# A change to a kernel

A Trainium2 kernel in raw Bass. Each change is traced through the code before it is run; then its result is given, and at the end why.

## The inputs

From the reference program:

~~~python
D_MODEL = 1024
BATCH = 1
SEQ = 512
DEPTH = 2
DEC_BATCH = 8
DEC_SEQ = 1
PAST_LEN = 512
PAGE_SIZE = 128
D_MIX = D_MODEL
ATTN_WIDTH = D_MIX // 2
CONV_CH = D_MIX - ATTN_WIDTH
HEAD_DIM = 64
N_HEADS = ATTN_WIDTH // (2 * HEAD_DIM)
N_SUB = 2 * N_HEADS
V_DIM = 2 * HEAD_DIM
ROT_DIM = HEAD_DIM // 4
ROPE_THETA = 500000.0
CONV_W = 31
CONV_BUF = CONV_W - 1
N_GROUPS = 4
EXP_PER_GROUP = 4
N_EXPERTS = N_GROUPS * EXP_PER_GROUP
TOP_K = 2
D_EXPERT = D_MODEL // 2
Q_BLOCK = 128
EPS = 1e-6
D_IN = 3 * ATTN_WIDTH + 2 * CONV_CH
kernel_name = 'hymba_diffattn_conformer_hiermoe_step'
_drawn_inputs = setup_inputs
def setup_inputs(seed: int = 0) -> dict:
    key = jax.random.key(seed)
    ks = jax.random.split(key, 32)
    f = jnp.float32
    n_pages = PAST_LEN // PAGE_SIZE
    n_phys = (DEC_BATCH * n_pages * 5) // 4
    nrm = lambda k, shape, s: jax.random.normal(k, shape, f) * s
    perm = jax.random.permutation(ks[5], n_phys)[:DEC_BATCH * n_pages]
    return {
        'x_prompt': nrm(ks[0], (BATCH, SEQ, D_MODEL), 1.0),
        'x_sample': nrm(ks[1], (DEC_BATCH, DEC_SEQ, D_MODEL), 1.0),
        'cache_k': nrm(ks[2], (DEPTH, n_phys, PAGE_SIZE, N_SUB, HEAD_DIM), 1.0),
        'cache_v': nrm(ks[3], (DEPTH, n_phys, PAGE_SIZE, N_HEADS, V_DIM), 1.0),
        'state_conv': nrm(ks[4], (DEPTH, DEC_BATCH, CONV_BUF, CONV_CH), 0.5),
        'page_table': perm.reshape(DEC_BATCH, n_pages).astype(jnp.int32),
        'norm1_g': 1.0 + nrm(ks[6], (DEPTH, D_MODEL), 0.02),
        'w_in': nrm(ks[7], (DEPTH, D_MODEL, D_IN), D_MODEL ** -0.5),
        'q_norm_g': 1.0 + nrm(ks[8], (DEPTH, HEAD_DIM), 0.02),
        'k_norm_g': 1.0 + nrm(ks[9], (DEPTH, HEAD_DIM), 0.02),
        'lam_q1': nrm(ks[10], (DEPTH, HEAD_DIM), 0.1),
        'lam_k1': nrm(ks[11], (DEPTH, HEAD_DIM), 0.1),
        'lam_q2': nrm(ks[12], (DEPTH, HEAD_DIM), 0.1),
        'lam_k2': nrm(ks[13], (DEPTH, HEAD_DIM), 0.1),
        'subln_g': 1.0 + nrm(ks[14], (DEPTH, V_DIM), 0.02),
        'conv_w': nrm(ks[15], (DEPTH, CONV_W, CONV_CH), CONV_W ** -0.5),
        'conv_b': nrm(ks[16], (DEPTH, CONV_CH), 0.02),
        'conv_ln_g': 1.0 + nrm(ks[17], (DEPTH, CONV_CH), 0.02),
        'conv_ln_b': nrm(ks[18], (DEPTH, CONV_CH), 0.02),
        'w_out': nrm(ks[19], (DEPTH, D_MIX, D_MODEL), D_MIX ** -0.5),
        'norm2_g': 1.0 + nrm(ks[20], (DEPTH, D_MODEL), 0.02),
        'w_router_group': nrm(ks[21], (DEPTH, D_MODEL, N_GROUPS), D_MODEL ** -0.5),
        'w_router_expert': nrm(ks[22], (DEPTH, D_MODEL, N_EXPERTS), D_MODEL ** -0.5),
        'w_gate': nrm(ks[23], (DEPTH, N_EXPERTS, D_MODEL, D_EXPERT), D_MODEL ** -0.5),
        'w_up': nrm(ks[24], (DEPTH, N_EXPERTS, D_MODEL, D_EXPERT), D_MODEL ** -0.5),
        'w_down': nrm(ks[25], (DEPTH, N_EXPERTS, D_EXPERT, D_MODEL), D_EXPERT ** -0.5),
    }
def setup_inputs(seed=0):
    import zlib
    import numpy as np
    out = dict(_drawn_inputs(seed))
    spreads = {}
    factors = {'subln_g': 15.433,
     'conv_ln_g': 7.567,
     'conv_ln_b': 16.23,
     'q_norm_g': 4.775,
     'lam_q1': 2.728,
     'lam_k1': 3.981,
     'norm2_g': 7.205}
    for name, (base, spread) in spreads.items():
        noise = np.random.default_rng([zlib.crc32(name.encode()), seed]).standard_normal(out[name].shape)
        drawn = base * np.exp(spread * noise) if base else spread * noise
        out[name] = __import__('jax').numpy.asarray(drawn.astype(out[name].dtype))
    for name, factor in factors.items():
        out[name] = (out[name] * factor).astype(out[name].dtype)
    return out
~~~

## The kernel

This version passes the check below. Parts that the changes do not touch are left out, as marked.

~~~python
import math
from contextlib import ExitStack
import numpy as np
import concourse.bass as bass
from concourse import mybir
ALU = mybir.AluOpType
ACT = mybir.ActivationFunctionType
AX = mybir.AxisListType.X
F32 = mybir.dt.float32
BF16 = mybir.dt.bfloat16
I32 = mybir.dt.int32
U32 = mybir.dt.uint32
P = 128
D = 1024
KC = D // P
SEQ, DEC = 512, 8
TOK = SEQ + DEC
TILES = SEQ // P + 1
SAMPLE = TILES - 1
DEPTH = 2
HEADS, SUBS, HD, VD = 4, 8, 64, 128
AW = 512
# ... lines 23 to 25 left out
TAPS = 31
BUF = TAPS - 1
TAPS_STEP = 15
CH = 4
GROUPS, EPG, EXPERTS = 4, 4, 16
# ... lines 31 to 34 left out
ROT = 8
THETA = 500000.0
RSQRT_SEED = 0x5F3759DF
SLOTS = 6
# ... lines 39 to 43 left out
FIXED = 2
# ... lines 45 to 49 left out
PAY = 10
# ... lines 51 to 58 left out
    one, two, out = 0, SINGLES, []
# ... lines 60 to 77 left out
    at, out = 0, {}
    for name, width in (("ident", P), ("before", P), ("ones", P), ("causal", P), ("iota", P),
                        ("cos", TILES * ROT), ("sin", TILES * ROT), ("own_seq", DEC * SUBS),
                        ("row_seq", DEC), ("pair", DEC * HEADS), ("even", 1), ("odd", 1), ("in_seq", 4), ("fold", 32),
                        ("pad_row", 1), ("valid", TILES), ("expert_of", EXPERTS * SPILL_J),
                        ("spill_j", EXPERTS * SPILL_J), ("spill_no", MAX_SPILL),
                        ("tile_pay", TILES * 3), ("eps", 1), ("tie", EXPERTS), ("rank_at", EXPERTS), ("shift", EXPERTS), ("upper", 1), ("lower_pad", 1),
# ... lines 85 to 88 left out
def const_table():
    where, width = const_layout()
# ... lines 91 to 151 left out
def hybrid_step(nc, a, o, x_rows, xn_rows):
# ... lines 153 to 165 left out
    with ExitStack() as ctx:
        def sb(name, shape, dt=F32):
            return ctx.enter_context(nc.sbuf_tensor(name, shape, dt))
        def sem(name):
            return ctx.enter_context(nc.semaphore(name))
        x = sb("x", [P, TILES, D])
        feat = sb("feat", [P, KC, TOK])
        ring = sb("ring", [P, SLOTS, KC * AW])
        w_last = sb("w_last", [P, KC * AW])
        v_rows = sb("v_rows", [P, TILES, AW])
        qk_t = sb("qk_t", [P, 2, HEADS, AW])
        u_t = sb("u_t", [P, CH, BUF + SEQ])
        conv = sb("conv", [P, CH, TOK])
        probs = sb("probs", [P, 4, AW])
        const = sb("const", [P, const_width])
        def cs(name, rows=P):
            at, width = where[name]
            return const[0:rows, at:at + width]
        ident = cs("ident")
        ones = cs("ones")
# ... lines 186 to 191 left out
        qk_rows = ring[:, 4, 0:4 * AW].rearrange("p (b s n) -> p b s n", b=2, s=2)
        qk_sq = ring[:, 4, 4 * AW:6 * AW].rearrange("p (s n) -> p s n", s=2)
        state = qk_t[0:4 * BUF, :, :, :].rearrange("p a h n -> p (a h) n")[:, 2:4, :]
        state_w = v_rows[0:4 * BUF, 3, :]
        conv_w_rows = v_rows[0:TAPS, 1, :]
        u_last = qk_t[0:BUF, 0, 0, :]
        u_new = qk_t[0:DEC, 0, 1, :]
        qk_new = qk_t[0:DEC, 0, 2, :]
        o_rows = u_t[:, 0, BUF:]
# ... lines 201 to 207 stand in the diff
        xe = qk_flat[:, 0:2 * D].rearrange("p (s n) -> p s n", s=2)
        ye = qk_flat[:, 2 * D:4 * D].rearrange("p (s n) -> p s n", s=2)
        xe_t = probs_flat.rearrange("p (s c n) -> p s c n", s=2, n=P)
# ... lines 211 to 215 left out
        conv_flat = conv[:, :, :].rearrange("p c n -> p (c n)")
        vec_rows = probs[0:32, 2, 0:P]
        lam_vec = probs[:, 2, P:P + 4 * HD].rearrange("p (s n) -> p s n", n=HD)
# ... lines 219 to 221 left out
        head_rows = sb("head_rows", [P, 2, HD])
        lam_rows = sb("lam_rows", [P, 2])
        conv_w = sb("conv_w", [P, CH, TAPS])
        w_route = sb("w_route", [P, KC, GROUPS + EXPERTS])
        u_smp = sb("u_smp", [P, CH, DEC])
# ... lines 227 to 234 left out
        rope = ring[:, 4, 6 * AW:7 * AW].rearrange("p (s n) -> p s n", s=4)
        mx = sb("mx", [P, 2, 2])
        zs = sb("zs", [P, 2, 2])
        rz = sb("rz", [P, 2, 2, HEADS])
        sn = sb("sn", [DEC, SUBS])
        sn_x = sb("sn_x", [DEC, DEC * SUBS])
# ... lines 241 to 267 left out
        pair_bank = [ctx.enter_context(nc.psum_tensor(f"pair{i}", [P, 2, 512], F32)) for i in range(2)]
        bank = [pair_bank[i // 2][:, i % 2, :] for i in range(4)]
# ... lines 270 to 304 left out
        smp_ok = sem("smp_ok")
# ... lines 306 to 308 left out
        ut_ok = sem("ut_ok")
# ... lines 310 to 314 left out
        qk_free = sem("qk_free")
        qk_ok = sem("qk_ok")
# ... lines 317 to 319 left out
        qkt_ok = sem("qkt_ok")
# ... lines 321 to 332 left out
        dec_in = sem("dec_in")
# ... lines 334 to 345 left out
        conv_ok = sem("conv_ok")
# ... lines 347 to 350 left out
        std_ok = sem("std_ok")
# ... lines 352 to 398 left out
        order = [SAMPLE] + list(range(SAMPLE))
        rows_of = [P] * SAMPLE + [DEC]
        items = [(qt, h) for qt in range(SAMPLE) for h in range(HEADS)]
        def cols(t):
            return slice(t * P, t * P + rows_of[t])
        def halves_of(u):
            return [slice(0, HALF), slice(HALF, P)] if u in PAIRED else [slice(0, P)]
        def adds_before(l, u):
            return 16 * (1 + l * EXPERTS + places_of(u)[0])
# ... lines 408 to 413 stand in the diff
        def load_heads(eng, l):
            eng.dma_start(head_rows[:, :, :].rearrange("p s n -> p (s n)"),
                          a["heads"][l:l + 1, 0:2 * HD].to_broadcast([P, 2 * HD])).then_inc(heads_in, 16)
            eng.dma_start(lam_vec.rearrange("p s n -> p (s n)"),
                          a["heads"][l:l + 1, 2 * HD:].to_broadcast([P, 4 * HD])).then_inc(heads_in, 16)
            eng.dma_start(lam_rows[:, :], a["lam_init"][l:l + 1].to_broadcast([P, 2])).then_inc(heads_in, 16)
        def load_state(eng, l):
# ... lines 421 to 423 left out
            for j in range(4):
                eng.dma_start(state_w[j * BUF:(j + 1) * BUF, :], a["conv_w"][l, 0:BUF, :]).then_inc(state_in, 16)
# ... lines 426 to 429 left out
        def _(sp):
            def unit(weights, s, load, l):
                dst = slots[s].rearrange("p (c n) -> p c n", n=weights.shape[3])
# ... lines 433 to 450 left out
            for l in range(DEPTH):
# ... lines 452 to 475 left out
                def query(b, half):
                    sp.dma_start(q_rep[:, half, :], q_scr[bass.ds(b, 1)].to_broadcast([P, AW])).then_inc(q_in[half], 16)
# ... lines 478 to 494 left out
                sp.dma_start(w_last[:, :].rearrange("p (c n) -> p c n", n=D),
                             w_out[bass.ds(l, 1), :, 4:KC, :].rearrange("a p c n -> p (a c) n")).then_inc(last_in, 16)
# ... lines 497 to 555 left out
            sp.dma_start(o["y_prompt"].rearrange("b s d -> (b s) d"), x_rows[0:SEQ, :]).then_inc(final_out, 16)
            sp.dma_start(o["y_sample"].rearrange("b s d -> (b s) d"), x_rows[SEQ:TOK, :]).then_inc(final_out, 16)
# ... lines 558 to 563 left out
        def _(pe):
            def turn(dst, src, rows):
                return pe.transpose(dst, src, ident[0:rows, 0:rows])
# ... lines 567 to 570 left out
            with pe.Fori(0, DEPTH) as l:
# ... lines 572 to 591 left out
                for c in range(CH):
                    if c >= 2:
                        pe.wait_ge(u_ok, l * CH + c - 1)
# ... lines 595 to 609 left out
                pe.matmul(bank[7][0:1, 0:1], ones[:, 0:1], ones[:, 0:1], start=True, stop=True).then_inc(su_ps, 1)
# ... lines 611 to 623 left out
                def qkv(i, ks=range(KC)):
                    t = order[i]
                    if i < 2:
                        pe.wait_ge(u_ok, l * CH + 3 + i)
                    if i >= 2:
                        pe.wait_ge(qk_free, l * TILES + i - 1)
                    if i >= 1:
                        pe.wait_ge(v_ok, l * TILES + i)
                    dst = (bank[2 * (i % 2)], bank[2 * (i % 2) + 1], bank[4])
                    for k in ks:
                        for j in range(3):
                            if i == 0 and k == 0:
                                pe.wait_ge(slot_in[j], l * 16 * loads_of(j) + 16)
                            mm = pe.matmul(dst[j][rows_at(t, j), :], feat[:, k, cols(t)],
                                           ring[:, j, k * AW:(k + 1) * AW], start=(k == 0), stop=(k == KC - 1))
                            if i == TILES - 1 and k == KC - 1:
                                mm.then_inc(slot_used[j], 1)
                    if ks[-1] < KC - 1:
                        return
                    if i == TILES - 1:
                        pe.wait_ge(qkt_ok, l * SAMPLE + 2)
                        mm = pe.matmul(bank[6][0:1, 0:1], ones[:, 0:1], ones[:, 0:1], start=True, stop=True)
                    mm.then_inc(qkv_ps, 1)
                def turn_qk(i):
                    pe.wait_ge(qk_ok, l * TILES + i + 1)
                    if i >= 2:
# ... lines 650 to 659 stand in the diff
                        mm = turn(bank[6][0:DEC, c * P:(c + 1) * P], u_smp[:, c, :], P)
                    mm.then_inc(ut_ps, 1)
                qkv(0)
# ... lines 663 to 706 stand in the diff
                    pe.wait_ge(a_ok, l * 16 + n + 1)
                    if n >= 1:
                        pe.wait_ge(at_ok, l * 16 + n)
                    if n == 0:
                        pe.wait_ge(v_ok, l * TILES + TILES)
                    for c in range(qt + 1):
                        mm = turn(bank[4][:, c * P:(c + 1) * P], probs[:, 2 * (n % 2), c * P:(c + 1) * P], P)
                    mm.then_inc(at_ps, 1)
                def values(n):
                    qt, h = items[n]
# ... lines 717 to 722 stand in the diff
                    mm.then_inc(pv_ps, 1)
                def turn_o(qt):
                    pe.wait_ge(o_ok, l * 2 * SAMPLE + 2 * qt + 2)
                    if qt >= 1:
                        pe.wait_ge(ot_ok, l * SAMPLE + qt)
                    else:
                        pe.wait_ge(dec_m, l + 1)
                    for h in range(HEADS):
                        mm = turn(bank[7][:, h * P:(h + 1) * P], o_rows[:, h * P:(h + 1) * P], P)
                    mm.then_inc(ot_ps, 1)
# ... lines 733 to 738 stand in the diff
                    pe.matmul(bank[7][0:DEC * SUBS, 0:1], sn_x[:, :], ones[0:DEC, 0:1], start=True, stop=True)\
                        .then_inc(dec_s, 1)
                def sampled_weights():
# ... lines 742 to 747 left out
                def sampled_new_values():
                    pe.wait_ge(dec_ok, l + 1)
                    pe.sem_inc(tick, 1)
                    pe.matmul(bank[5][0:DEC * HEADS, :], a_new, v_rows[0:DEC, SAMPLE, :], start=True, stop=False)
                def sampled_values(b):
                    for j in range(PAGES):
                        slot = (b % 2) * PAGES + j
                        pe.wait_ge(page_in[slot], l * 128 + (b // 2) * 16 + 80)
                        mm = pe.matmul(bank[5][32 * j:32 * j + DEC * HEADS, :], a_wide[:, b, j, :], pages[:, slot, :],
                                       start=(b == 0 and j > 0), stop=(b == DEC - 1))
                    mm.then_inc(v_used, 1)
                scores(0)
                scores(1)
# ... lines 761 to 767 stand in the diff
                        turn_o(n // 4 - 1)
                    if n == 5:
                        sampled_scores()
# ... lines 771 to 778 left out
                pe.matmul(bank[2][0:1, 0:1], ones[:, 0:1], ones[:, 0:1], start=True, stop=True).then_inc(dec_o, 1)
# ... lines 780 to 786 left out
                def sampled_norms():
                    pe.wait_ge(dec_q, l + 1)
                    pe.matmul(bank[5][:, 0:32], ones, o_dec[:, 1, :], start=True, stop=True).then_inc(dec_r, 1)
# ... lines 790 to 842 left out
                width = TILES * EXPERTS
# ... lines 844 to 982 left out
        def _(act):
# ... lines 984 to 991 left out
            with act.Fori(0, DEPTH) as l:
# ... lines 993 to 1014 left out
                for c in range(CH):
                    act.wait_ge(u_ps, l * CH + c + 1)
                    if c >= 2:
                        act.wait_ge(u_ok, l * CH + c - 1)
                    act.activation(sig_rows[:, c % 2, :], bank[2 * (c % 2) + 1][:, :], ACT.Sigmoid).then_inc(sig_ok, 1)
                act.wait_ge(su_ps, l * 2 + 1)
                for half in range(2):
                    last = act.activation(su_rows[:, half, :], bank[5 + half][:, :], ACT.Copy)
                last.then_inc(su_ok, 1)
# ... lines 1024 to 1027 left out
                def rows_of_u():
                    act.wait_ge(ut_ps, l + 1)
                    act.activation(u_last, bank[5][0:BUF, :], ACT.Copy)
                    act.activation(u_new, bank[6][0:DEC, :], ACT.Copy).then_inc(ut_ok, 1)
                    act.wait_ge(ut_ok, l + 1)
# ... lines 1033 to 1038 left out
                def squares(i):
                    t = order[i]
                    n = rows_of[t]
                    act.wait_ge(qkv_ps, l * TILES + i + 1)
                    act.activation(v_rows[0:n, t, :], bank[4][rows_at(t, 2), :], ACT.Copy).then_inc(v_ok, 1)
                    for j in range(2):
                        for h in range(SUBS):
                            act.activation(qk_sq[0:n, j, h * HD:(h + 1) * HD],
                                           bank[2 * (i % 2) + j][rows_at(t, j), h * HD:(h + 1) * HD], ACT.Square,
                                           accum_out=ss[0:n, SUBS * j + h:SUBS * j + h + 1])
                    act.drain()
                    if i >= 1:
                        act.wait_ge(qk_free, l * TILES + i)
                    root(rs[0:n, 0:16], ss[0:n, 0:16], 1.0 / HD, n).then_inc(qsq_ok, 1)
                    act.wait_ge(v_ok, l * TILES + i + 1)
                    dst = v_sample[at_l] if t == SAMPLE else v_prompt[at_l][:, t]
                    act.dma_start(dst.rearrange("a p n -> (a p) n"), v_rows[0:n, t, :]).then_inc(v_out, 16)
                def keys_out(i):
                    t = order[i]
                    n = rows_of[t]
                    act.wait_ge(qk_ok, l * TILES + i + 1)
                    dst = k_sample[at_l] if t == SAMPLE else k_prompt[at_l][:, t]
                    if i == 0:
                        act.dma_start(q_scr, qk_rows[0:DEC, 0, 0, :]).then_inc(q_out, 16)
                    act.dma_start(dst.rearrange("a p n -> (a p) n"), qk_rows[0:n, i % 2, 1, :]).then_inc(k_out[i % 2], 16)
                    if i >= 1:
                        act.wait_ge(qkt_ps, l * SAMPLE + i)
                        if i == 1:
# ... lines 1067 to 1073 stand in the diff
                    for g in range(PAGES):
                        for h in range(SUBS):
                            row = qk_prod[:, b % 2, g, h * HD:(h + 1) * HD]
                            act.activation(row, row, ACT.Copy, accum_out=sc_dec[:, g, b * SUBS + h:b * SUBS + h + 1])
                    act.drain().then_inc(prod_read[b % 2], 1)
                squares(0)
                keys_out(0)
                squares(1)
                rows_of_u()
                score_sums(0)
                def squares_of_conv():
                    act.wait_ge(xc_ok, l + 1)
                    for c in range(CH):
# ... lines 1087 to 1103 stand in the diff
                    act.wait_ge(max_ok, l * 16 + n + 1)
# ... lines 1105 to 1111 stand in the diff
                def weights_out(n):
                    qt, h = items[n]
                    width = (qt + 1) * P
# ... lines 1115 to 1119 left out
                    act.activation(att_t[:, n % 2, 0:width], bank[4][:, 0:width], ACT.Copy).then_inc(at_ok, 1)
                def heads_out(qt):
                    act.wait_ge(ot_ps, l * SAMPLE + qt + 1)
                    act.activation(feat[:, 0:HEADS, cols(qt)], bank[7][:, :].rearrange("p (h n) -> p h n", h=HEADS),
# ... lines 1124 to 1133 stand in the diff
                                       accum_out=small[0:DEC * SUBS, 10:11]).then_inc(dec_e, 1)
                    if n % 4 == 2 and n > 4:
                        heads_out(n // 4 - 1)
                act.wait_ge(dec_o, l + 1)
                act.wait_ge(cn_ok, l * 2 + 2)
                for c in range(CH):
                    last = act.activation(feat[:, 4 + c, :], conv[:, c, :], ACT.Silu, bias=vec[:, LB + c:LB + c + 1],
                                          scale=vec[:, LG + c:LG + c + 1])
                last.then_inc(cat_ok, 1)
                act.activation(o_wide, bank[5][:, :], ACT.Copy).then_inc(dec_w, 1)
# ... lines 1144 to 1186 left out
                with act.If(n_spill > 0):
                    with act.Fori(0, n_spill) as i:
# ... lines 1189 to 1192 left out
                        act.activation(hid_t[:, 0, :, :], bank[6][:, :].rearrange("p (c n) -> p c n", c=FC), ACT.Copy)\
                            .then_inc(sp_htok, 1)
                        act.wait_ge(sp_dn, m + 1)
                        act.activation(ye[:, 0, 0:F], bank[0][:, :], ACT.Copy, scale=gate[:, UNITS:UNITS + 1])\
                            .then_inc(sp_y, 1)
        @block.gpsimd
        def _(pool):
            pool.dma_start(x_rows[TOK:TOK + P, :], a["x_prompt"].rearrange("b s d -> (b s) d")[0:P, :])\
# ... lines 1201 to 1207 stand in the diff
                        pool.wait_ge(q_in[half], l * 64 + g * 16 + 16)
                        pool.wait_ge(prod_read[half], l * 4 + g + 1)
                        pool.tensor_tensor(
# ... lines 1211 to 1216 stand in the diff
                def gather(e):
                    b = e % 2
# ... lines 1219 to 1223 left out
                    pool.indirect_dma_start(out=xe[:, b, :], out_offset=None, in_=xn_rows[:, :],
                                            in_offset=bass.IndirectOffsetOnAxis(ap=rows_g[:, e:e + 1], axis=0),
                                            bounds_check=TOK - 1, oob_is_err=False).then_inc(xe_in[b], 16)
# ... lines 1227 to 1249 left out
                with pool.If(n_spill > 0):
                    with pool.Fori(0, n_spill) as i:
# ... lines 1252 to 1254 left out
                        pool.indirect_dma_start(
                            out=xe[:, 0, :], out_offset=None, in_=xn_rows[:, :],
                            in_offset=bass.IndirectOffsetOnAxis(ap=rows_g[:, UNITS:UNITS + 1], axis=0),
                            bounds_check=TOK - 1, oob_is_err=False).then_inc(sp_xe, 16)
# ... lines 1259 to 1267 left out
        def _(v):
            def tt(out, in0, in1, op):
                return v.tensor_tensor(out, in0, in1, op)
# ... lines 1271 to 1292 left out
            with v.Fori(0, DEPTH) as l:
                def squares_sum(t):
                    n = rows_of[t]
                    v.wait_ge(x_in[t], l * 16 + 16)
                    src = x[0:n, t, :].rearrange("p (s n) -> p s n", s=2)
# ... lines 1298 to 1332 left out
                v.tensor_tensor_reduce(out=qk_prod[:, 0, 0, 0:HD], in0=lam_vec[:, 0, :], in1=lam_vec[:, 1, :],
                                       scale=1.0, scalar=0.0, op0=ALU.mult, op1=ALU.add, accum_out=small[:, 0:1])
                v.tensor_tensor_reduce(out=qk_prod[:, 0, 1, 0:HD], in0=lam_vec[:, 2, :], in1=lam_vec[:, 3, :],
                                       scale=1.0, scalar=0.0, op0=ALU.mult, op1=ALU.add, accum_out=small[:, 1:2])
# ... lines 1337 to 1342 left out
                def glu(c):
                    v.wait_ge(sig_ok, l * CH + c + 1)
                    tt(u_t[:, c, BUF:], bank[2 * (c % 2)][:, :], sig_rows[:, c % 2, :], ALU.mult).then_inc(u_ok, 1)
                def glu_sampled():
                    v.wait_ge(su_ok, l * 2 + 2)
                    tt(u_smp[:, :, :], bank[7][:, 2 * P:2 * P + CH * DEC].rearrange("p (c n) -> p c n", c=CH),
                       sig_smp[:, :, :], ALU.mult).then_inc(smp_ok, 1)
                def convolve(c, first=0, last=(TAPS - 1) // TAPS_STEP):
                    acc = conv[:, c, 0:SEQ]
                    v.drain()
                    if first == 0:
                        v.tensor_scalar(acc, u_t[:, c, 0:SEQ], conv_w[:, c, 0:1], vec[:, CB + c:CB + c + 1],
                                        ALU.mult, ALU.add)
                        v.drain()
                    with v.Fori(first, last) as g:
                        for i in range(TAPS_STEP):
                            w = g * TAPS_STEP + (i + 1)
# ... lines 1360 to 1375 stand in the diff
                    n = rows_of[t]
                    v.wait_ge(qsq_ok, l * TILES + i + 1)
                    v.reciprocal(rs[0:n, 0:16], rs[0:n, 0:16])
                    v.drain()
                    if i == 2:
                        v.wait_ge(q_out, l * 16 + 16)
                    if i >= 2:
                        v.wait_ge(k_out[i % 2], 16 * K_OUTS[i % 2] * l + 16 * (i // 2))
                    if i >= 3:
                        v.wait_ge(qkt_ps, l * SAMPLE + i - 2)
                    for j in range(2):
                        last = tt(qk_rows[0:n, i % 2, j, :].rearrange("p (h d) -> p h d", d=HD),
# ... lines 1388 to 1417 stand in the diff
                    v.reciprocal(rs_conv, rs_conv)
                def normalise(two):
                    part = conv[:, two:two + 2, :]
                    tt(part, part, rs_conv.unsqueeze(1).to_broadcast([P, 2, TOK]), ALU.mult).then_inc(cn_ok, 1)
                def score_sums(b):
                    v.wait_ge(k_used, l * DEC + b + 1)
                    for g in range(PAGES):
                        last = v.tensor_reduce(sc_dec[:, g, b * SUBS:(b + 1) * SUBS],
                                               qk_prod[:, b % 2, g, :].rearrange("p (h d) -> p h d", d=HD), AX, ALU.add)
                    last.then_inc(prod_read[b % 2], 1)
                v.wait_ge(state_in, l * 16 * N_STATE_DMAS + 16 * N_STATE_DMAS)
                tt(state[:, :, :], state[:, :, :], state_w.unsqueeze(1).to_broadcast([4 * BUF, 2, AW]), ALU.mult)\
                    .then_inc(st_ok, 1)
                v.tensor_scalar(head_rows[:, 0, :], head_rows[:, 0, :], SCALE, None, ALU.mult)
                glu(0)
                convolve(0)
                glu(1)
                glu(2)
# ... lines 1436 to 1442 stand in the diff
                    y = conv[:, c, SEQ:TOK]
# ... lines 1444 to 1480 stand in the diff
                    width = (qt + 1) * P
                    v.wait_ge(exp_ok, l * 16 + n + 1)
                    v.reciprocal(rz[:, qt % 2, :, h], zs[:, n % 2, :])
                    v.drain()
                    v.tensor_scalar(tmp[:, 2:3], rz[:, qt % 2, 1, h:h + 1], zs[:, n % 2, 0:1], small[:, 4:5],
                                    ALU.mult, ALU.mult)
                    v.drain()
                    p0, p1 = probs[:, 2 * (n % 2), 0:width], probs[:, 2 * (n % 2) + 1, 0:width]
                    v.scalar_tensor_tensor(p0, p1, tmp[:, 2:3], p0, ALU.mult, ALU.add).then_inc(a_ok, 1)
                def finish_rows(qt):
                    o3 = o_rows.rearrange("p (h n) -> p h n", h=HEADS)
                    v.drain()
                    v.wait_ge(pv_ps, l * 16 + 4 * qt + 4)
                    if qt >= 1:
                        v.wait_ge(ot_ps, l * SAMPLE + qt)
                    tt(o3, bank[6][:, :].rearrange("p (h n) -> p h n", h=HEADS),
                       rz[:, qt % 2, 0, :].unsqueeze(2).to_broadcast([P, HEADS, P]), ALU.mult).then_inc(o_ok, 1)
# ... lines 1498 to 1503 left out
                    tt(o3, o3, rs[:, 0:4].unsqueeze(2).to_broadcast([P, HEADS, P]), ALU.mult).then_inc(o_ok, 1)
                R = DEC * SUBS
                def sampled_max():
# ... lines 1507 to 1511 left out
                    v.tensor_reduce(small[0:R, 9:10], s_dec, AX, ALU.max, negate=True).then_inc(dec_m, 1)
                def sampled_combine():
                    v.wait_ge(dec_e, l + 1)
                    v.reciprocal(small[0:R, 11:12], small[0:R, 10:11])
                    v.tensor_scalar(small[0:R, 12:13], cs("odd", R), small[0:R, 4:5], cs("even", R), ALU.mult, ALU.add)
                    v.drain()
                    tt(small[0:R, 13:14], small[0:R, 12:13], small[0:R, 11:12], ALU.mult)
                    v.tensor_scalar(c_dec[:, 32:40], cs("row_seq", R), s_dec[:, PAST:PAST + 1], None, ALU.mult)
                    v.drain()
                    v.tensor_scalar(c_dec[:, 0:32], cs("pair", R), small[0:R, 13:14], None, ALU.mult).then_inc(dec_c, 1)
                def sampled_weights_out():
                    v.wait_ge(dec_a, l + 1)
                    for b in range(DEC):
                        own = slice(b * HEADS, (b + 1) * HEADS)
                        v.tensor_copy(a_wide[:, b, :, own], bank[5][:, 0:P].rearrange("p (g n) -> p g n", g=PAGES)[:, :, own])
                    v.tensor_copy(a_new[:, :], bank[5][0:DEC, P:P + 32]).then_inc(dec_ok, 1)
                    v.memset(u_t[:, 3, 0:BUF], 0.0)
# ... lines 1529 to 1543 stand in the diff
                        sampled_combine()
                    if n == 8:
                        sampled_weights_out()
# ... lines 1547 to 1552 left out
                for h in range(HEADS):
                    v.tensor_copy(o_dec[:, 0, h * DEC:(h + 1) * DEC], bank[4][:, h * 32 + h:(h + 1) * 32:HEADS])
# ... lines 1555 to 1665 left out
                def early_rows():
# ... lines 1667 to 1670 left out
                    src = bank[1][:, 0:FIXED * PAY].rearrange("p (e c) -> p e c", c=PAY)
# ... lines 1672 to 1713 left out
                def slot_rows(src, row, g, f, at, known=0):
                    v.tensor_copy(f[:, :, 4:], src)
                    v.drain()
                    src = f[:, :, 4:]
# ... lines 1718 to 1740 left out
                for u in range(UNITS):
                    v.wait_ge(idx_ps, l * LISTS + u + 1)
                    for q, rows in zip(places_of(u), halves_of(u)):
                        wide = [P, TILES, rows.stop - rows.start]
                        last = tt(hot[:, u % 2, :, rows], cs("iota")[:, rows].unsqueeze(1).to_broadcast(wide),
                                  key_s[:, :, q:q + 1].to_broadcast(wide), ALU.is_equal)
                    last.then_inc(hot_ok, 1)
# ... lines 1748 to 1836 left out
def kernel(**inputs):
# ... lines 1838 to 1851 left out
    first = [0.8 - 0.6 * math.exp(-0.3 * i) for i in range(DEPTH)]
# ... lines 1853 to 1859 left out
~~~

## The check

Each version is built for the chip and then run in the instruction-level simulator with its race detector on. The run must end, and the outputs must be finite and agree with the reference within bounds. A version can fail by a data race, a semaphore race, a deadlock, NaN or inf, wrong values, a read of memory that it has not written, or a refusal by the build. The simulator fills memory that was never written with NaN and refuses most reads of bytes that still belong to an earlier tile.

## Change 1, to the kernel above

~~~diff
--- before.py
+++ after.py
@@ -201,7 +201,7 @@
         o_sq = u_t[:, 1, BUF:]
         probs_flat = probs[:, :, :].rearrange("p s n -> p (s n)")
         s_dec = u_t[0:DEC * SUBS, 3, 0:PAST + 1]
-        rs_conv = ring[:, 0, 0:TOK]
+        rs_conv = ring[:, 3, 0:TOK]
         sq_conv = u_t[:, :, BUF:]
         qk_flat = qk_t[:, :, :, :].rearrange("p a h n -> p (a h n)")
         q_scr = nc.dram_tensor("q_scr", (DEC, AW), F32, kind="Internal").ap()
@@ -408,6 +408,12 @@
         def rows_at(t, j):
             at = 32 * j if t == SAMPLE else 0
             return slice(at, at + rows_of[t])
+        def turned_bank(i, j):
+            return bank[7 if j and i == TILES - 1 else 5 + j]
+        def score_bank(n):
+            if n < HEADS:
+                return bank[2 + n % 2][:, 0:2 * P].rearrange("p (j n) -> p j n", j=2)
+            return pair_bank[n % 2]
         def load_vectors(eng, l):
             eng.dma_start(vec_rows[0:29, :], a["vectors"][l]).then_inc(params_in, 16)
             eng.dma_start(conv_w_rows, a["conv_w"][l]).then_inc(params_in, 16)
@@ -650,10 +656,10 @@
                         pe.wait_ge(qkt_ok, l * SAMPLE + i - 1)
                     for j in range(2):
                         for h in range(HEADS):
-                            mm = turn(bank[5 + j][:, h * P:(h + 1) * P], qk_rows[:, i % 2, j, h * P:(h + 1) * P], P)
+                            mm = turn(turned_bank(i, j)[:, h * P:(h + 1) * P], qk_rows[:, i % 2, j, h * P:(h + 1) * P], P)
                     mm.then_inc(qkt_ps, 1)
                 def turn_u():
-                    pe.wait_ge(smp_ok, l + 1)
+                    pe.wait_ge(smp_ok, l * 2 + 2)
                     for c in range(CH):
                         turn(bank[5][0:BUF, c * P:(c + 1) * P], u_t[:, c, SEQ:SEQ + BUF], P)
                     for c in range(CH):
@@ -663,44 +669,45 @@
                 qkv(1)
                 turn_u()
                 def means():
-                    pe.wait_ge(conv_ok, l * 2 + 2)
-                    pe.wait_ge(qk_free, l * TILES + TILES - 1)
+                    pe.wait_ge(conv_ok, l + 1)
+                    pe.wait_ge(qkt_ok, l * SAMPLE + 2)
                     for c in range(CH):
-                        pe.matmul(bank[2][:, :], ones, conv[:, c, 0:SEQ], start=(c == 0), stop=(c == CH - 1))
+                        pe.matmul(bank[7][:, :], ones, conv[:, c, 0:SEQ], start=(c == 0), stop=(c == CH - 1))
                     for c in range(CH):
-                        mm = pe.matmul(bank[3][:, 0:DEC], ones, conv[:, c, SEQ:TOK], start=(c == 0), stop=(c == CH - 1))
+                        mm = pe.matmul(bank[5][:, 0:DEC], ones, conv[:, c, SEQ:TOK], start=(c == 0), stop=(c == CH - 1))
                     mm.then_inc(mean_ps, 1)
                 def variances():
                     pe.wait_ge(csq_ok, l + 1)
                     for c in range(CH):
-                        pe.matmul(bank[2][:, :], ones, sq_conv[:, c, :], start=(c == 0), stop=(c == CH - 1))
+                        pe.matmul(bank[7][:, :], ones, sq_conv[:, c, :], start=(c == 0), stop=(c == CH - 1))
                     for c in range(CH):
-                        mm = pe.matmul(bank[3][:, 0:DEC], ones, u_smp[:, c, :], start=(c == 0), stop=(c == CH - 1))
+                        mm = pe.matmul(bank[5][:, 0:DEC], ones, u_smp[:, c, :], start=(c == 0), stop=(c == CH - 1))
                     mm.then_inc(var_ps, 1)
-                for i in range(2, TILES):
-                    qkv(i)
-                    if i == 2:
-                        pe.wait_ge(ut_ok, l + 1)
-                    if i == TILES - 1:
-                        means()
-                    turn_qk(i - 1)
+                qkv(2)
+                pe.wait_ge(ut_ok, l + 1)
+                turn_qk(1)
+                qkv(3)
+                turn_qk(2)
+                qkv(4, range(KC // 2))
+                means()
+                qkv(4, range(KC // 2, KC))
                 variances()
-                turn_qk(TILES - 1)
                 def scores(n):
                     qt, h = items[n]
-                    if n == 1:
-                        pe.wait_ge(std_ok, l + 1)
                     if n == 0:
-                        pe.wait_ge(qkt_ok, l * SAMPLE + SAMPLE)
+                        pe.wait_ge(qk_free, l * TILES + TILES - 1)
+                    if h == 0 and n > 0:
+                        pe.wait_ge(qkt_ok, l * SAMPLE + qt + 1)
+                    if n == HEADS:
                         pe.wait_ge(qk_free, l * TILES + TILES)
                     if n >= 2:
                         pe.wait_ge(exp_ok, l * 16 + n - 1)
                     width = (qt + 1) * P
                     for j in range(2):
-                        pe.matmul(bank[2 * (n % 2) + j][:, 0:width], qk_t[64 * j:64 * j + 64, 0, h, cols(qt)],
+                        pe.matmul(score_bank(n)[:, j, 0:width], qk_t[64 * j:64 * j + 64, 0, h, cols(qt)],
                                   qk_t[64 * j:64 * j + 64, 1, h, 0:width], start=True, stop=False)
                     for j in range(2):
-                        mm = pe.matmul(bank[2 * (n % 2) + j][:, qt * P:width], ident, cs("causal"), start=False, stop=True)
+                        mm = pe.matmul(score_bank(n)[:, j, qt * P:width], ident, cs("causal"), start=False, stop=True)
                     mm.then_inc(s_ps, 1)
                 def turn_att(n):
                     qt, h = items[n]
@@ -717,6 +724,8 @@
                     pe.wait_ge(at_ok, l * 16 + n + 1)
                     if h == 0 and qt >= 1:
                         pe.wait_ge(o_ok, l * 2 * SAMPLE + 2 * qt - 1)
+                    if n == 0:
+                        pe.wait_ge(qkt_ok, l * SAMPLE + SAMPLE - 1)
                     for c in range(qt + 1):
                         mm = pe.matmul(bank[6][:, h * P:(h + 1) * P], att_t[:, n % 2, c * P:(c + 1) * P],
                                        v_rows[:, c, h * P:(h + 1) * P], start=(c == 0), stop=(c == qt))
@@ -733,6 +742,7 @@
                 def sampled_scores():
                     pe.wait_ge(dec_in, l + 1)
                     pe.wait_ge(prod_read[0], l * 4 + 5)
+                    pe.wait_ge(qkt_ok, l * SAMPLE + SAMPLE)
                     pe.sem_inc(tick, 1)
                     for g in range(PAGES):
                         turn(bank[5][0:DEC * SUBS, g * P:(g + 1) * P], sc_dec[:, g, :], P)
@@ -761,7 +771,12 @@
                 for n in range(16):
                     if n + 2 < 16:
                         scores(n + 2)
+                    if n == 0:
+                        pe.wait_ge(std_ok, l + 1)
+                        turn_qk(TILES - 2)
                     turn_att(n)
+                    if n == 1:
+                        turn_qk(TILES - 1)
                     if n >= 1:
                         values(n - 1)
                     if n % 4 == 2 and n > 4:
@@ -1067,7 +1082,7 @@
                             act.wait_ge(u_out, l * 48 + 48)
                         for j in range(2):
                             last = act.activation(qk_t[:, j, :, cols(t)],
-                                                  bank[5 + j][:, :].rearrange("p (h n) -> p h n", h=HEADS), ACT.Copy)
+                                                  turned_bank(i, j)[:, :].rearrange("p (h n) -> p h n", h=HEADS), ACT.Copy)
                         last.then_inc(qkt_ok, 1)
                 def score_sums(b):
                     act.wait_ge(k_used, l * DEC + b + 1)
@@ -1087,17 +1102,16 @@
                         act.activation(sq_conv[:, c, :], conv[:, c, 0:SEQ], ACT.Square)
                     act.activation(u_smp[:, :, :], conv[:, :, SEQ:TOK], ACT.Square).then_inc(csq_ok, 1)
                 for i in range(2, TILES):
-                    squares(i)
                     if i == TILES - 1:
                         squares_of_conv()
-                    keys_out(i - 1)
-                    if i < 4:
+                    squares(i)
+                    if i < TILES - 1:
+                        keys_out(i - 1)
                         score_sums(2 * i - 2)
                 act.wait_ge(var_ps, l + 1)
-                act.activation(rs_conv[:, 0:SEQ], bank[2][:, :], ACT.Sqrt, bias=cs("eps"), scale=1.0 / AW)
-                act.activation(rs_conv[:, SEQ:TOK], bank[3][:, 0:DEC], ACT.Sqrt, bias=cs("eps"), scale=1.0 / AW)\
+                act.activation(rs_conv[:, 0:SEQ], bank[7][:, :], ACT.Sqrt, bias=cs("eps"), scale=1.0 / AW)
+                act.activation(rs_conv[:, SEQ:TOK], bank[5][:, 0:DEC], ACT.Sqrt, bias=cs("eps"), scale=1.0 / AW)\
                     .then_inc(std_ok, 1)
-                keys_out(TILES - 1)
                 def exps(n):
                     qt, h = items[n]
                     width = (qt + 1) * P
@@ -1105,7 +1119,7 @@
                     if n >= 2:
                         act.wait_ge(at_ps, l * 16 + n - 1)
                     for j in range(2):
-                        last = act.activation(probs[:, 2 * (n % 2) + j, 0:width], bank[2 * (n % 2) + j][:, 0:width],
+                        last = act.activation(probs[:, 2 * (n % 2) + j, 0:width], score_bank(n)[:, j, 0:width],
                                               ACT.Exp, bias=mx[:, n % 2, j:j + 1],
                                               accum_out=zs[:, n % 2, j:j + 1])
                     last.then_inc(exp_ok, 1)
@@ -1124,10 +1138,13 @@
                                    ACT.Copy, scale=vec[:, SUB + 1:SUB + 2]).then_inc(ot_ok, 1)
                 exps(0)
                 exps(1)
+                keys_out(TILES - 2)
                 for n in range(16):
                     weights_out(n)
                     if n + 2 < 16:
                         exps(n + 2)
+                    if n == 1:
+                        keys_out(TILES - 1)
                     if n == 6:
                         act.wait_ge(dec_m, l + 1)
                         act.activation(s_dec, s_dec, ACT.Exp, bias=small[0:DEC * SUBS, 9:10],
@@ -1201,7 +1218,29 @@
                 .then_inc(y_add, 16)
             pool.wait_ge(start_in, 16)
             with pool.Fori(0, DEPTH) as l:
-                with pool.Fori(0, 4) as g:
+                def weigh_and_turn(i):
+                    t = order[i]
+                    n = rows_of[t]
+                    pool.wait_ge(qk_free, l * TILES + i + 1)
+                    for j in range(2):
+                        q4 = qk_rows[0:n, i % 2, j, :].rearrange("p (h d) -> p h d", d=HD)
+                        pool.tensor_tensor(q4, q4, head_rows[0:n, j:j + 1, :].to_broadcast([n, SUBS, HD]), ALU.mult)
+                    pool.drain()
+                    both = qk_rows[0:n, i % 2, :, :].rearrange("p s (h d) -> p (s h) d", d=HD)
+                    x1, x2 = both[:, :, 0:ROT], both[:, :, ROT:2 * ROT]
+                    tab = [cs(name)[0:n, t * ROT:(t + 1) * ROT].unsqueeze(1).to_broadcast([n, 16, ROT])
+                           for name in ("cos", "sin")]
+                    r = [rope[0:n, j, :].rearrange("p (h d) -> p h d", d=ROT) for j in range(4)]
+                    pool.tensor_tensor(r[0], x1, tab[0], ALU.mult)
+                    pool.tensor_tensor(r[1], x2, tab[1], ALU.mult)
+                    pool.tensor_tensor(r[2], x2, tab[0], ALU.mult)
+                    pool.tensor_tensor(r[3], x1, tab[1], ALU.mult)
+                    pool.drain()
+                    pool.tensor_tensor(x1, r[0], r[1], ALU.subtract)
+                    pool.tensor_tensor(x2, r[2], r[3], ALU.add)
+                    pool.drain().then_inc(qk_ok, 1)
+                weigh_and_turn(0)
+                for g in range(4):
                     for half in range(2):
                         for j in range(4):
                             pool.wait_ge(page_in[half * 4 + j], l * 128 + g * 16 + 16)
@@ -1211,6 +1250,7 @@
                             qk_prod[:, half, :, :], pages[:, half * 4:half * 4 + 4, :],
                             q_rep[:, half:half + 1, :].to_broadcast([P, PAGES, AW]), ALU.mult)\
                             .then_inc(k_used, 1)
+                    weigh_and_turn(g + 1)
                 pool.wait_ge(rows_out, l * 160 + 160)
                 pool.wait_ge(idx_ok, l * 2 + 1)
                 pool.sem_inc(tick, 1)
@@ -1360,16 +1400,16 @@
                             v.scalar_tensor_tensor(acc, u_t[:, c, bass.ds(w, SEQ)], conv_w[:, c, bass.ds(w, 1)], acc,
                                                    ALU.mult, ALU.add)
                             v.drain()
-                def convolve_in_bank(c, first, last):
-                    acc = bank[7][:, :]
+                def convolve_in_bank(c, acc, first, last, begun=True):
                     v.drain()
                     for w in range(first, last):
                         src = u_t[:, c, w:w + SEQ]
                         if w == 0:
                             v.tensor_scalar(acc, src, conv_w[:, c, 0:1], vec[:, CB + c:CB + c + 1], ALU.mult, ALU.add)
                         else:
+                            so_far = acc if begun or w > first else conv[:, c, 0:SEQ]
                             dst = conv[:, c, 0:SEQ] if w == TAPS - 1 else acc
-                            v.scalar_tensor_tensor(dst, src, conv_w[:, c, w:w + 1], acc, ALU.mult, ALU.add)
+                            v.scalar_tensor_tensor(dst, src, conv_w[:, c, w:w + 1], so_far, ALU.mult, ALU.add)
                         v.drain()
                 def rows_norm(i):
                     t = order[i]
@@ -1388,30 +1428,12 @@
                                   bank[2 * (i % 2) + j][rows_at(t, j), :].rearrange("p (h d) -> p h d", d=HD),
                                   rs[0:n, 8 * j:8 * j + 8].unsqueeze(2).to_broadcast([n, SUBS, HD]), ALU.mult)
                     last.then_inc(qk_free, 1)
-                    v.drain()
-                    for j in range(2):
-                        q4 = qk_rows[0:n, i % 2, j, :].rearrange("p (h d) -> p h d", d=HD)
-                        tt(q4, q4, head_rows[0:n, j:j + 1, :].to_broadcast([n, SUBS, HD]), ALU.mult)
-                    v.drain()
-                    both = qk_rows[0:n, i % 2, :, :].rearrange("p s (h d) -> p (s h) d", d=HD)
-                    x1, x2 = both[:, :, 0:ROT], both[:, :, ROT:2 * ROT]
-                    tab = [cs(name)[0:n, t * ROT:(t + 1) * ROT].unsqueeze(1).to_broadcast([n, 16, ROT])
-                           for name in ("cos", "sin")]
-                    r = [rope[0:n, j, :].rearrange("p (h d) -> p h d", d=ROT) for j in range(4)]
-                    tt(r[0], x1, tab[0], ALU.mult)
-                    tt(r[1], x2, tab[1], ALU.mult)
-                    tt(r[2], x2, tab[0], ALU.mult)
-                    tt(r[3], x1, tab[1], ALU.mult)
-                    v.drain()
-                    tt(x1, r[0], r[1], ALU.subtract)
-                    tt(x2, r[2], r[3], ALU.add)
-                    v.drain().then_inc(qk_ok, 1)
                 def centre():
                     v.wait_ge(mean_ps, l + 1)
-                    v.scalar_tensor_tensor(conv[:, :, 0:SEQ], bank[2][:, :].unsqueeze(1).to_broadcast([P, CH, SEQ]),
+                    v.scalar_tensor_tensor(conv[:, :, 0:SEQ], bank[7][:, :].unsqueeze(1).to_broadcast([P, CH, SEQ]),
                                            -1.0 / AW, conv[:, :, 0:SEQ], ALU.mult, ALU.add)
                     v.scalar_tensor_tensor(conv[:, :, SEQ:TOK],
-                                           bank[3][:, 0:DEC].unsqueeze(1).to_broadcast([P, CH, DEC]),
+                                           bank[5][:, 0:DEC].unsqueeze(1).to_broadcast([P, CH, DEC]),
                                            -1.0 / AW, conv[:, :, SEQ:TOK], ALU.mult, ALU.add).then_inc(xc_ok, 1)
                 def inverse_of_conv():
                     v.wait_ge(std_ok, l + 1)
@@ -1436,7 +1458,8 @@
                 convolve(1, 0, 1)
                 glu(3)
                 glu_sampled()
-                convolve(1, 1)
+                convolve_in_bank(1, bank[6][:, :], TAPS_STEP + 1, TAPS, begun=False)
+                v.drain().then_inc(smp_ok, 1)
                 v.drain()
                 v.wait_ge(st_ps, l + 1)
                 for c in range(CH):
@@ -1444,37 +1467,40 @@
                     v.tensor_scalar(y, u_smp[:, c, :], conv_w[:, c, BUF:TAPS], vec[:, CB + c:CB + c + 1],
                                     ALU.mult, ALU.add)
                     v.drain()
-                    last = tt(y, y, bank[7][:, c * DEC:(c + 1) * DEC], ALU.add)
-                last.then_inc(conv_ok, 1)
+                    tt(y, y, bank[7][:, c * DEC:(c + 1) * DEC], ALU.add)
                 rows_norm(0)
-                tt(qk_new, qk_rows[0:DEC, 0, 0, :], qk_rows[0:DEC, 0, 1, :], ALU.mult)
-                v.drain()
-                v.tensor_reduce(sn[:, :], qk_new.rearrange("p (h d) -> p h d", d=HD), AX, ALU.add)
-                v.drain()
-                tt(sn_x[:, :].rearrange("p (b h) -> p b h", h=SUBS),
-                   sn[:, :].unsqueeze(1).to_broadcast([DEC, DEC, SUBS]),
-                   cs("own_seq", DEC).rearrange("p (b h) -> p b h", h=SUBS), ALU.mult)
-                convolve_in_bank(2, 0, 21)
+                def new_key_scores():
+                    v.wait_ge(qk_ok, l * TILES + 1)
+                    tt(qk_new, qk_rows[0:DEC, 0, 0, :], qk_rows[0:DEC, 0, 1, :], ALU.mult)
+                    v.drain()
+                    v.tensor_reduce(sn[:, :], qk_new.rearrange("p (h d) -> p h d", d=HD), AX, ALU.add)
+                    v.drain()
+                    tt(sn_x[:, :].rearrange("p (b h) -> p b h", h=SUBS),
+                       sn[:, :].unsqueeze(1).to_broadcast([DEC, DEC, SUBS]),
+                       cs("own_seq", DEC).rearrange("p (b h) -> p b h", h=SUBS), ALU.mult)
+                convolve_in_bank(2, bank[7][:, :], 0, 16)
+                new_key_scores()
                 rows_norm(1)
                 score_sums(1)
-                convolve_in_bank(2, 21, TAPS)
-                convolve_in_bank(3, 0, 11)
+                convolve_in_bank(2, bank[7][:, :], 16, TAPS)
+                convolve_in_bank(3, bank[7][:, :], 0, 7)
                 rows_norm(2)
                 score_sums(3)
-                convolve_in_bank(3, 11, TAPS)
+                convolve_in_bank(3, bank[7][:, :], 7, TAPS)
                 v.drain().then_inc(conv_ok, 1)
+                rows_norm(3)
                 score_sums(5)
-                rows_norm(3)
                 centre()
-                rows_norm(4)
-                inverse_of_conv()
+                score_sums(6)
+                score_sums(7)
+                v.drain().then_inc(dec_in, 1)
                 def softmax_a(n):
                     qt, h = items[n]
                     width = (qt + 1) * P
                     v.wait_ge(s_ps, l * 16 + n + 1)
                     if n >= 2:
                         v.wait_ge(exp_ok, l * 16 + n - 1)
-                    v.tensor_reduce(mx[:, n % 2, :], pair_bank[n % 2][:, :, 0:width], AX, ALU.max, negate=True)\
+                    v.tensor_reduce(mx[:, n % 2, :], score_bank(n)[:, :, 0:width], AX, ALU.max, negate=True)\
                         .then_inc(max_ok, 1)
                 def softmax_b(n):
                     qt, h = items[n]
@@ -1529,15 +1555,12 @@
                 v.wait_ge(ut_ps, l + 1)
                 softmax_a(0)
                 softmax_a(1)
+                rows_norm(TILES - 1)
+                inverse_of_conv()
                 for n in range(16):
                     softmax_b(n)
                     if n + 2 < 16:
                         softmax_a(n + 2)
-                    if n == 2:
-                        score_sums(6)
-                    if n == 3:
-                        score_sums(7)
-                        v.drain().then_inc(dec_in, 1)
                     if n == 6:
                         sampled_max()
                     if n == 7:
~~~

### Trace

1. The hunks, in order.
 - `rs_conv` moves from `ring[:, 0]` to `ring[:, 3]`.
 - New `turned_bank` (5, 6, or 7 for the last k turn) and `score_bank` (n<4: halves of one bank, 2 or 3; otherwise a pair).
 - `turn_u` waits `smp_ok` at `l * 2 + 2`.
 - `means`/`variances` move to banks 7 and 5; `conv_ok` counts once a layer.
 - PE order: `qkv(4)` is split around `means`; `turn_qk(3)` and `turn_qk(4)` move into the attention loop.
 - `scores`, `values(0)` and `sampled_scores` get new waits.
 - ACT: `squares_of_conv` precedes `squares(4)`; `keys_out(3)` and `keys_out(4)` come later.
 - Pool: `weigh_and_turn` takes over head weights and rope and increments `qk_ok`; the g loop is unrolled.
 - Vector: `convolve_in_bank` takes `acc` and `begun`; the order of norms, score sums and convolutions changes.

2. `rs_conv`. ACT writes it after `var_ps`; Vector reads it up to `cn_ok`. `qkv` reads only `ring[:, j]` for j=0..2, and rows, squares and rope sit in slot 4. What SP loads into slot 3, and when, is in left-out lines, so this place stays open.

3. Tap coverage of channel 1. `convolve(1, 0, 1)` does w=0, then g=0 gives w=1..15. The new call runs w=16..30. At w=16 `so_far` is `conv[:, c, 0:SEQ]`, since `begun` is False and `w > first` is false; later taps read bank 6; w=30 writes back to `conv`. Channel 2 runs 0..15 then 16..30; channel 3 runs 0..6 then 7..30. No tap is lost.

4. Is bank 6 free for that call? ACT reads banks 5 and 6 into `su_rows`, then increments `su_ok`; `glu_sampled` waits `su_ok` at `l * 2 + 2`, ahead of the call. `qkv(0)` and `qkv(1)` use banks 0 to 4. `turn_u` writes bank 6 only after `smp_ok` 2, whose second increment is on the drain behind the convolution. That closes it.

5. Pool's rope. `weigh_and_turn(i)` waits `qk_free` i+1, from the multiply that fills `qk_rows[i % 2]`. All operands are SBUF, so no PSUM rule is broken. Each partition stays on its own core, so the Trainium skill's warning in "GPSIMD Engine Reference" about cores reading each other's partitions does not apply. `drain().then_inc(qk_ok, 1)` publishes it. Does Vector overwrite a buffer early? `rows_norm(2)` waits `k_out[0]` 16, `rows_norm(3)` waits `k_out[1]` 16 and `qkt_ps` 1, `rows_norm(4)` waits `k_out[0]` 32 and `qkt_ps` 2; each key DMA follows `qk_ok`. Ordered.

6. `qk_new` lies in `qk_t[0:DEC, 0, 2, :]`, and `keys_out(1)` writes columns 0:128 of every head there. `new_key_scores` drains after its reduce, then `rows_norm(1)` gives `qk_free` 2, Pool gives `qk_ok` 2, PE turns, ACT copies. The write is behind the read.

7. Deadlock walk, layer 0. Vector `rows_norm(0)` → Pool weigh(0), `qk_ok` 1 → ACT `keys_out(0)` gives `q_out` → queries → Pool g=0, `k_used` 1, 2. Vector passes `new_key_scores`, does `rows_norm(1)`, then `score_sums(1)` with `k_used` 2. ACT `score_sums(0)` gives `prod_read[0]`. Pool weigh(1), g=1 needs `prod_read` 2 on both halves: met. ACT `squares(2)`, `keys_out(1)` (`qkt_ps` 1 from `turn_qk(1)`), `score_sums(2)` at `k_used` 3: met by g=1.

8. Middle trip. Vector `rows_norm(2)` → weigh(2); `score_sums(3)` takes `k_used` 4. g=2 needs `prod_read` 3 from sums 2 and 3. ACT `squares(3)`, `keys_out(2)`, `score_sums(4)` at `k_used` 5. Vector `conv_ok`, `rows_norm(3)`, `score_sums(5)` at 6. PE `means` needs `conv_ok` 1 and `qkt_ok` 2 from `keys_out(2)`: met. `centre`, then sums 6 and 7 from g=3, which needs weigh(3) and sums 4 and 5.

9. Tail. ACT squares give `csq_ok`; PE finishes `qkv(4)`, `variances`, `scores(0)` with `qk_free` 4, `scores(1)`. ACT `squares(4)`, `std_ok`, `exps(0)`, `exps(1)`. Vector maxima, `rows_norm(4)`, `inverse_of_conv`. PE `scores(2)` with `exp_ok` 1, then `turn_qk(3)` with `qk_ok` 4 lets `keys_out(3)` through. At n=1 `turn_qk(4)` needs `qk_ok` 5 from weigh(4) and `qkt_ok` 3: both come. `keys_out(4)` follows `exps(3)`. No cycle in the printed lines.

10. Bank reuse there. `turn_qk(3)` uses 5 and 6 after `std_ok`; `turn_qk(4)` uses 5 and 7 after `qkt_ok` 3; `values(0)` uses 6 after `qkt_ok` 3; `sampled_scores` takes 5 after `qkt_ok` 4. `scores(0)` takes bank 2 after `rows_norm(3)` read it; `scores(4)` takes banks 0 and 1 after `qk_free` 5; `scores(5)` takes 2 and 3 after `exp_ok` 4. No collision.

11. `scores(0)`: do the two halves of one bank survive the accumulation? `score_bank(0)` is `bank[2][:, 0:2 * P]`, 128 columns per j, all within one 2 KiB bank. PE's writes land in issue order:
 - j=0, columns 0:128, `start=True, stop=False`;
 - j=1, columns 128:256, `start=True, stop=False`;
 - j=0, columns 0:128, `ident` times `cs("causal")`, `start=False`;
 - j=1 likewise.
 
 All write 128 partitions, so all four quadrants. The Trainium skill's "PSUM — Partial Sum Buffer" states that a starting matmul clears the written-bits of the whole bank over its quadrants, and a later non-starting matmul overwrites where the bit is clear.

12. So the second matmul clears the bits of columns 0:128 without touching the data. The third finds them clear and overwrites the scores of sub 0 with the mask alone; `qt * P:width` is 0:128 at qt=0, so the whole half goes. The fourth finds its bits set and adds correctly. In the old code j chose separate banks, `bank[2 * (n % 2) + j]`, where a start in one leaves the other alone; for n>=4 `pair_bank` still does that.

13. Effect: n=0..3 cover all four heads of the first 128 prompt rows, in both layers. Going by its name and use, the mask is 0 where a key is allowed and strongly negative elsewhere, so the first softmax becomes uniform over earlier keys. The true scores are spread, with `q_norm_g` scaled by 4.775, so rows 1..127 change substantially. The exponentials and sums stay finite, and `zs` is at least 1 because the maximum is subtracted. The error runs through the sub-norm into `y_prompt`, and through layer 0 into layer 1's keys and values.

14. Weighing. The orderings traced close on printed lines. The open item is slot 3's reload, which would be a data race if SP refills it early. The written-bit fault occurs on every schedule. The forecast is finite but wrong values in the first prompt tile.

Verdict before the run: it gives wrong values (chance of passing: 4 in 100).

### Result

The version failed with a data race.

~~~text
PsumBankConflict: PSUM bank conflict (core 0): PE WRITE(pair1) and the earlier PE WRITE(pair1) both use PSUM bank 2, partitions 0-31, and nothing orders them: the earlier instruction is PE instruction #304 and engine PE is only synchronized with PE instructions through #282. PSUM collision: two Tensor Engine matmuls from different row tiles (stationary operands at SBUF partitions 0 and 64, tiling mode 64x128) write the same PSUM bank quadrant (partitions 0-127 and 0-127) without ordering. The PE array runs different row tiles of one tiling mode concurrently; on trn2 this is NRT error 1004 (PSUM_COLLISION) at 4 or more fp32 columns per matmul and silently wrong sums at 1-2 columns.
Prior Instruction I-2659 :  PE Matmult wait:S[qk_free]>=R[PE_tmp_2322] out=[dt.float32@pair1_set:[[1024, 128], [1, 128]]] in=[dt.float32@qk_t_set+2048:[[4096, 64], [1, 128]], dt.float32@qk_t_set:[[4096, 64], [1, 128]]] start_tensor_calc=True stop_tensor_calc=False tile_size=(64, 128) tile_position=(0, 0) 
Current Instruction I-2660 :  PE Matmult out=[dt.float32@pair1_set+128:[[1024, 128], [1, 128]]] in=[dt.float32@qk_t_set+264192:[[4096, 64], [1, 128]], dt.float32@qk_t_set+262144:[[4096, 64], [1, 128]]] start_tensor_calc=True stop_tensor_calc=False tile_size=(64, 128) tile_position=(64, 0) 
~~~

## Trying a fix

The message names two PE writes, I-2659 and I-2660, in bank 2 (pair1), partitions 0-31, columns 0 and 128. They are the j=0 and j=1 score matmuls of scores(0). Their stationary operands, `qk_t[64 * j:64 * j + 64, ...]`, start at partitions 0 and 64, so they are different row tiles with only queue order between them. Change 1 brought this about with the `score_bank` line that packs both halves into `bank[2 + n % 2]`; heads 0 to 3 all do it. Step 11's shared bank also loses written-bits. This repair gives each j its own bank. Banks 0 and 1 still hold `qkv(4)`, and 5, 6 and 7 are in use, which leaves pair 1 for all four. One pair then needs each score group to wait for the preceding exponentials.

~~~diff
--- before.py
+++ after.py
@@ -413,5 +413,5 @@
         def score_bank(n):
             if n < HEADS:
-                return bank[2 + n % 2][:, 0:2 * P].rearrange("p (j n) -> p j n", j=2)
+                return pair_bank[1]
             return pair_bank[n % 2]
         def load_vectors(eng, l):
@@ -701,5 +701,7 @@
                     if n == HEADS:
                         pe.wait_ge(qk_free, l * TILES + TILES)
-                    if n >= 2:
+                    if 1 <= n < HEADS:
+                        pe.wait_ge(exp_ok, l * 16 + n)
+                    elif n >= 2:
                         pe.wait_ge(exp_ok, l * 16 + n - 1)
                     width = (qt + 1) * P
~~~

Rows 0 and 64 now write banks 2 and 3, so neither collision nor bit clearing remains. The new waits put scores(1) to scores(3) behind `exps(n - 1)`, itself behind `softmax_a(n - 1)`. scores(4) goes to pair 0 after `qk_free` 5. The waits add no cycle: `exps(0)` and `exps(1)` precede `keys_out(TILES - 2)`, and `exps(2)` needs only `turn_att(0)`, issued before scores(3). The main risk is a hidden second fault, above all the unseen refill of slot 3 under `rs_conv`. Chance of passing: 63 in 100.

The patched version passed the check.

The run confirms that separate banks per j remove the collision; the patched version was not run on a chip. It orders more than needed: heads 1 to 3 wait for the preceding head's exponentials. "Leaves pair 1 for all four" is false: pair 0 is free after `qk_free` 5, so `scores(2)` and `scores(3)` could take it behind that wait (`scores(1)` could not, since `rows_norm(TILES - 1)` comes after `softmax_a(1)`), and bank 6 is idle until `turn_qk(TILES - 2)`. "Needs only `turn_att(0)`" is false too: `exps(2)` also waits `max_ok` 3. What SP loads into slot 3, and when, stands in left-out lines; the passing run reported no race there, and slot 3 was not tested alone.

## Why change 1 failed

The deciding rule is in the run's message and in the Trainium skill's "PSUM — Partial Sum Buffer": matmuls from different row tiles of one tiling mode may not write one bank and quadrant at the same time, and queue order does not keep them apart.

A chip is harmed: the page gives error 1004 at four or more fp32 columns, and each of these matmuls writes 128. In the starting kernel `bank[2 * (n % 2) + j]` kept the two row tiles in separate banks.

The trace in hindsight. Step 11 reached the right lines and drew the wrong first failure. It took "PE's writes land in issue order" as enough and asked only about the written-bits. Step 10 closed with "No collision" after testing the reuse of banks from one use to the next, never the two matmuls of one head. Step 14 then took the orderings as closed, which they were not for these two writes.

The same PSUM page that gives issue order also sets row tiles apart, and "TensorE: Matmul & The Clock Gate" describes them overlapping. The operand slice with `64 * j` was the sign to look for.

The written-bit fault of step 12 follows from the page, but no run shows it, since the race is met first. The patched version lacks it: each bank holds one group at a time. The forecast should have been a data race, from the lines of step 11.

To carry over. When a change packs two matmul outputs into one PSUM bank and quadrant, compare the start partitions of the stationary operands: 64-row operands at partitions 0 and 64 are different row tiles, and PE queue order does not keep their writes apart. Separate banks, a wait on the first matmul's completion or an explicit drain between them keeps them apart.
